# A change to a kernel

A Trainium2 kernel in Tile. Each change is traced through the code before it is run; then its result is given, and at the end why.

## The inputs

From the reference program:

~~~python
D_MODEL = 1024
BATCH = 1
SEQ = 512
DEPTH = 2
GLA_HEADS = 4
GLA_DK = 64
GLA_DV = 128
GLA_RANK = 16
GLA_TAU = 16.0
GLA_CHUNK = 64
DIFF_HEADS = 4
DIFF_DH = 64
DIFF_DV = 2 * DIFF_DH
Q_BLOCK = 128
A_QK = GLA_HEADS * GLA_DK
A_V = GLA_HEADS * GLA_DV
B_QK = DIFF_HEADS * 2 * DIFF_DH
B_V = DIFF_HEADS * DIFF_DV
EVEN_IN = 2 * A_QK + 2 * A_V + GLA_RANK + 2 * B_QK + B_V
EVEN_MIX = A_V + B_V
DIL_PATTERNS = ((128, 1), (512, 4), (2048, 16))
DIL_GROUPS = 3
DIL_HEADS = 4
DIL_DH = 128
ODD_IN = DIL_GROUPS * 3 * DIL_HEADS * DIL_DH
ODD_MIX = DIL_HEADS * DIL_DH
D_FF = 2816
CONV_W = 3
EPS = 1e-6
N_EVEN = (DEPTH + 1) // 2
N_ODD = DEPTH // 2
kernel_name = "hybrid_gla_diffattn_dilated_convffn"
_drawn_inputs = setup_inputs
def setup_inputs(seed: int = 0) -> dict:
    key = jax.random.key(seed)
    ks = iter(jax.random.split(key, 32))
    nrm = lambda shape, scale: jax.random.normal(next(ks), shape, jnp.float32) * scale
    gain = lambda shape: 1.0 + nrm(shape, 0.02)
    return {
        "x": nrm((BATCH, SEQ, D_MODEL), 1.0),
        "norm_mix": gain((DEPTH, D_MODEL)),
        "norm_ffn": gain((DEPTH, D_MODEL)),
        "ev_w_in": nrm((N_EVEN, D_MODEL, EVEN_IN), D_MODEL ** -0.5),
        "ev_w_a2": nrm((N_EVEN, GLA_RANK, A_QK), GLA_RANK ** -0.5),
        "ev_b_a": nrm((N_EVEN, A_QK), 0.1),
        "ev_gla_gain": gain((N_EVEN, GLA_DV)),
        "ev_dq_gain": gain((N_EVEN, DIFF_DH)),
        "ev_dk_gain": gain((N_EVEN, DIFF_DH)),
        "ev_lq1": nrm((N_EVEN, DIFF_DH), 0.1),
        "ev_lk1": nrm((N_EVEN, DIFF_DH), 0.1),
        "ev_lq2": nrm((N_EVEN, DIFF_DH), 0.1),
        "ev_lk2": nrm((N_EVEN, DIFF_DH), 0.1),
        "ev_diff_gain": gain((N_EVEN, DIFF_DV)),
        "ev_w_out": nrm((N_EVEN, EVEN_MIX, D_MODEL), EVEN_MIX ** -0.5),
        "od_w_in": nrm((N_ODD, D_MODEL, ODD_IN), D_MODEL ** -0.5),
        "od_q_gain": gain((N_ODD, DIL_DH)),
        "od_k_gain": gain((N_ODD, DIL_DH)),
        "od_w_out": nrm((N_ODD, ODD_MIX, D_MODEL), ODD_MIX ** -0.5),
        "ffn_w_up": nrm((DEPTH, D_MODEL, 2 * D_FF), D_MODEL ** -0.5),
        "ffn_conv_w": nrm((DEPTH, CONV_W, 1, 2 * D_FF), CONV_W ** -0.5),
        "ffn_conv_b": nrm((DEPTH, 2 * D_FF), 0.01),
        "ffn_w_down": nrm((DEPTH, D_FF, D_MODEL), D_FF ** -0.5),
    }
def setup_inputs(seed=0):
    import zlib
    import numpy as np
    out = dict(_drawn_inputs(seed))
    spreads = {}
    factors = {'norm_ffn': 3.058,
     'ev_b_a': 3.018,
     'ev_gla_gain': 6.433,
     'ev_dq_gain': 4.656,
     'ev_dk_gain': 5.064,
     'ev_lq1': 6.298,
     'ev_lk1': 8.0,
     'ev_diff_gain': 4.884,
     'od_q_gain': 8.0,
     'od_k_gain': 8.0,
     'ffn_conv_b': 6.316,
     'ev_lq2': 8.0,
     'ev_lk2': 8.0}
    for name, (base, spread) in spreads.items():
        noise = np.random.default_rng([zlib.crc32(name.encode()), seed]).standard_normal(out[name].shape)
        drawn = base * np.exp(spread * noise) if base else spread * noise
        out[name] = __import__('jax').numpy.asarray(drawn.astype(out[name].dtype))
    for name, factor in factors.items():
        out[name] = (out[name] * factor).astype(out[name].dtype)
    return out
~~~

## The kernel

This version passes the check below. Parts that the changes do not touch are left out, as marked.

~~~python
import heapq
from contextlib import ExitStack
import numpy as np
import concourse.bass as bass
import concourse.tile as tile
from concourse import mybir
from concourse._compat import with_exitstack
F32 = mybir.dt.float32
F32R = mybir.dt.float32r
BF16 = mybir.dt.bfloat16
I32 = mybir.dt.int32
AF = mybir.ActivationFunctionType
ALU = mybir.AluOpType
AX = mybir.AxisListType
PSUM = bass.MemoryType.PSUM
P = 128
S = 512
D = 1024
DC = D // P
NT = S // P
DFF = 2816
NF = DFF // P
EPS = 1e-6
NEG = -1e30
C_ID, C_LT, C_SM = 0, P, 2 * P
C_KEEP = C_SM + 8
C_E0, C_E1, C_B, C_SU, C_MC, C_MB, C_MD = (C_KEEP + i * P for i in range(7))
C_N = C_MD + P
def constants():
    i = np.arange(P)
    col, row = i[None, :], i[:, None]
    same = (row // 64) == (col // 64)
    c = np.zeros((P, C_N), np.float32)
    c[:, C_ID:C_ID + P] = np.eye(P)
    c[:, C_E0:C_E0 + P] = np.where((col < 64) & (row <= col), -1 / 16, 0)
    c[:, C_E1:C_E1 + P] = np.where(col < 64, np.where((row > col) & (row < 64), 1 / 16, 0),
                                   np.where((row >= 64) & (row <= col), -1 / 16, 0))
    c[:, C_B:C_B + P] = np.where(same & (row <= col), 1 / 16, 0)
    c[:, C_SU:C_SU + P] = np.where(row > col, 1 / 16, 0)
    c[:, C_MC:C_MC + P] = np.where(col > row, NEG, 0)
    c[:, C_MB:C_MB + P] = np.where(col < row, NEG, 0)
    c[:, C_MD:C_MD + P] = np.where((row % 4 == col % 4) & (col <= row), 0, NEG)
    c[:, C_LT:C_LT + P] = np.where(row <= col, 1, 0)
    c[:, C_SM + 0] = 1 / 16
    c[:, C_SM + 1] = np.where(i < 64, 1 / 16, 0)
    c[:, C_SM + 2] = np.where(i < 64, 1, 0)
    c[:, C_SM + 3] = np.where(i < 64, 0.125, 0)
    c[:, C_SM + 4] = np.where(i < 64, 0, 0.125)
    c[:, C_SM + 5] = 1.0
    c[:, C_SM + 6] = EPS
    return c
@with_exitstack
def trunk_kernel(ctx: ExitStack, tc: tile.TileContext, x, norm_mix, norm_ffn, ev_w_in, ev_w_a2, ev_b_a,
# ... lines 54 to 57 left out
    V, A, G, T = nc.vector, nc.scalar, nc.gpsimd, nc.tensor
    per = ctx.enter_context(tc.tile_pool(name="per", bufs=1))
    wp = ctx.enter_context(tc.tile_pool(name="wp", bufs=2))
    sm = ctx.enter_context(tc.tile_pool(name="sm", bufs=4))
    tmp = ctx.enter_context(tc.tile_pool(name="tmp", bufs=2))
    ps = ctx.enter_context(tc.tile_pool(name="ps", bufs=8, space=PSUM))
    dr = ctx.enter_context(tc.tile_pool(name="dr", bufs=1, space=bass.MemoryType.DRAM))
    ctx.enter_context(tc.manual_schedule(engines={T.engine}))
    def bank():
        return ps.tile([P, 512], F32, name="bank")
    LN_EXP = "natural_log_exp_and_others"
    A.preload_act_table_set(LN_EXP)
    cst = per.tile([P, C_KEEP], F32, name="cst")
    A.dma_start(cst[:, C_ID:C_ID + P], consts[:, C_ID:C_ID + P])
    ident = cst[:, C_ID:C_ID + P]
    ones = cst[:, C_SM + 5:C_SM + 6]
    def con(c0, n=P):
        return cst[:, c0:c0 + n]
    SLAB = 1088
    slabs = []
    def add(src, a, b):
        slabs.append((src, a, b))
    def rows(w, r0, nk, c0, n):
        return w[r0:r0 + nk * P, c0:c0 + n].rearrange("(k p) n -> p k n", p=P)
    loaded = []
    def load_next():
        src, a, b = slabs[len(loaded)]
        n = a * b
        raw = wp.tile([P, SLAB], F32, name="raw", bufs=3)
        hi = wp.tile([P, SLAB], F32R, name="hi", bufs=3)
        lo = wp.tile([P, SLAB], F32R, name="lo", bufs=3)
        nc.sync.dma_start(raw[:, :n].rearrange("p (a b) -> p a b", a=a), src)
        for c0 in range(0, n, SLAB):
            c1 = min(n, c0 + SLAB)
            A.activation(hi[:, c0:c1], raw[:, c0:c1], AF.Copy)
            V.tensor_tensor(out=lo[:, c0:c1], in0=raw[:, c0:c1], in1=hi.bitcast(F32)[:, c0:c1], op=ALU.subtract)
        v = [t[:, :n].rearrange("p (a b) -> p a b", a=a) for t in (hi, lo)]
        loaded.append(v)
    used = [0]
    def slab():
        i = used[0]
        used[0] += 1
        while len(loaded) < min(i + 3, len(slabs)):
            load_next()
        return loaded[i]
    w0, w1 = ev_w_in[0], od_w_in[0]
    def add_tok(w, c0, n):
        for k0 in range(0, DC, 2):
            add(rows(w, k0 * P, 2, c0, n), 2, n) if n == 512 else None
        if n != 512:
            for k0 in (0, 4):
                add(rows(w, k0 * P, 4, c0, n), 4, n)
# ... lines 110 to 114 left out
    LEAD = 2
    GROUPS = ((0, 8), (8, 8), (16, 6))
    def add_ffn(i):
        for gi, (f0, n) in enumerate(GROUPS):
            for j in range(f0 + (gi > 0), f0 + n + (gi < 2)):
                for half in (0, DFF):
                    add(rows(ffn_w_up[i], 0, 8, half + j * P, P), 8, P)
            for c in range(DC):
                add(rows(ffn_w_down[i], f0 * P, n, c * P, P), n, P)
# ... lines 124 to 129 left out
    xT = per.tile([P, DC, S], F32, name="xT")
    hhi = per.tile([P, DC, S], F32R, name="hhi")
    hlo = per.tile([P, DC, S], F32R, name="hlo")
    def split(hi, lo, src, gain):
        if gain is None:
            A.activation(hi, src, AF.Copy)
            V.tensor_tensor(out=lo, in0=src, in1=hi.bitcast(F32), op=ALU.subtract)
        else:
            A.activation(hi, src, AF.Copy, scale=gain)
            V.scalar_tensor_tensor(out=lo, in0=src, scalar=gain, in1=hi.bitcast(F32), op0=ALU.mult, op1=ALU.subtract)
    def rsqrt(dst, ss, scale):
        shape = list(dst.shape)
        a = sm.tile(shape, F32, name=f"rs_a{shape[1]}")
        y = sm.tile(shape, F32, name=f"rs_y{shape[1]}")
        u = sm.tile(shape, F32, name=f"rs_u{shape[1]}")
        V.tensor_scalar(a, ss, scale, EPS, ALU.mult, ALU.add)
        A.activation(y, a, AF.Ln)
        A.activation(y, y, AF.Exp, scale=-0.5)
        V.tensor_tensor(out=u, in0=y, in1=y, op=ALU.mult)
        V.scalar_tensor_tensor(out=u, in0=u, scalar=-0.5, in1=a, op0=ALU.mult, op1=ALU.mult)
        V.scalar_tensor_tensor(out=dst, in0=u, scalar=1.5, in1=y, op0=ALU.add, op1=ALU.mult)
    def to_h(c, gain):
        split(hhi[:, c], hlo[:, c], xT[:, c], gain[:, c:c + 1])
    sqacc = [None]
    def sumsq(c, first):
        if first:
            sqacc[0] = per.tile([P, S], F32, name="sqacc", tag="row", bufs=1)
            A.activation(sqacc[0], xT[:, c], AF.Square)
        else:
            sq = tmp.tile([P, S], F32, name="sq")
            A.activation(sq, xT[:, c], AF.Square)
            V.tensor_tensor(out=sqacc[0], in0=sqacc[0], in1=sq, op=ALU.add)
    def rstd_of(cols):
        n = len(cols)
        pb = bank()
        for i, v in enumerate(cols):
            T.matmul(pb[:, i:i + 1], v, ones, start=(i == 0), stop=(i == n - 1))
        r = per.tile([P, n], F32, name=f"rstd{n}", bufs=2)
        rsqrt(r, pb[:, :n], 1.0 / D)
        return r
    def rstd_rows(r):
        pb = bank()
        for t in range(NT):
            T.matmul(pb[:, t * P:(t + 1) * P], r[:, t:t + 1].to_broadcast([P, P]), ident, start=(t == 0), stop=(t == NT - 1))
        bc = per.tile([P, S], F32, name="rstd_bc", tag="row", bufs=1)
        A.activation(bc, pb, AF.Copy)
        return bc
    prm = per.tile([P, 40], F32, name="prm")
# ... lines 178 to 182 left out
    g_dqk = prm[:, 36:37]
    conv = [per.tile([P, 4, 2 * NF], F32, name=f"conv{i}") for i in range(2)]
    lam = per.tile([P, 1], F32, name="lam")
    maskb = per.tile([P, 4, P], BF16, name="maskb")
    bident, b_mc, b_mb, b_md = (maskb[:, i] for i in range(4))
    rstd = per.tile([P, NT], F32, name="rstd4", bufs=2)
    now = [0.0]
    events = []
    count = [0]
    def at(delay, fn, tag):
        count[0] += 1
        heapq.heappush(events, (now[0] + delay, count[0], tag, fn))
    def fire():
        while events and events[0][0] <= now[0]:
            heapq.heappop(events)[3]()
    def pe(us):
        now[0] += us
    def run(steps):
        for us in steps:
            pe(us)
            fire()
    def drain(tag):
        while any(e[2] == tag for e in events):
            e = heapq.heappop(events)
            now[0] = max(now[0], e[0])
            e[3]()
    PASS = 0.216 / 512
    def tok_gemm(n, lhs, evict, before=None):
# ... lines 211 to 226 left out
    def nat(v, t):
        return v[:, t * P:(t + 1) * P]
    def feat_gemm(nk, ncol, rhi, rlo, evict):
        whi, wlo = slab()
        for d in range(ncol // P):
            ps = bank()
            for k in range(nk):
                for j, (w, r) in enumerate(((whi, rhi), (wlo, rhi), (whi, rlo))):
                    T.matmul(ps, w[:, k, d * P:(d + 1) * P], r(k), start=(k == 0 and j == 0),
                             stop=(k == nk - 1 and j == 2))
            evict(d, ps)
            yield 3 * nk * 512 * PASS
    def add_x(d, ps):
        V.tensor_tensor(out=xT[:, d], in0=xT[:, d], in1=ps, op=ALU.add)
    def heads(v, n=4):
        return v.rearrange("p (h d) -> p h d", h=n)
    def norm_scale(src, nh, r=None):
        sq = tmp.tile([P, S], F32, name="sq")
# ... lines 245 to 248 left out
        ss = sm.tile([P, nh], F32, name=f"ss{nh}")
        V.tensor_reduce(out=ss, in_=heads(sq, nh), axis=AX.X, op=ALU.add)
        rr = sm.tile([P, nh], F32, name=f"rr{nh}")
# ... lines 252 to 255 left out
    def transposes(src):
        pt = bank()
        for h in range(4):
            T.transpose(pt[:, h * P:(h + 1) * P], src[:, h * P:(h + 1) * P], ident)
        pe(0.43)
        return heads(pt)
    def qk_evict(dst, gain, nh, r, tag, then=None):
        def f(t, ps):
            rr = norm_scale(ps, nh, r(t))
            qn = tmp.tile([P, S], F32, name="qn", bufs=3)
            V.tensor_tensor(out=heads(qn, nh), in0=heads(ps, nh),
                            in1=rr.unsqueeze(2).to_broadcast([P, nh, 512 // nh]), op=ALU.mult)
            def tr():
                pt = transposes(qn)
                if gain is None:
                    A.activation(dst[:, :, t * P:(t + 1) * P], pt, AF.Copy)
                else:
                    A.activation(dst[:, :, t * P:(t + 1) * P], pt, AF.Copy, scale=gain)
                if then is not None:
                    then(t)
            at(6.5 + t, tr, tag)
        return f
    def scaled(dst, r, c0=0, n=512, then=None):
        def f(t, ps):
            A.activation(dst[:, t, c0:c0 + n], ps[:, :n], AF.Copy, scale=r(t))
            if then is not None:
                then(t)
        return f
    def r0(t):
        return rstd[:, t:t + 1]
    with tc.tile_pool(name="m0", bufs=1) as m0, tc.tile_pool(name="t0", bufs=2) as t0:
        def t8(name, dt=F32):
            return m0.tile([P, 4, 512], dt, name=name, tag="t8", bufs=8)
        def t2(shape, name):
            return t0.tile(shape, F32, name=name, tag="t2", bufs=9)
        xh = [t8(f"xh{i}") for i in range(2)]
        xv = x[0].rearrange("(t p) d -> p t d", p=P)
        rowsa = t2([16, P], "rowsa")
        A.dma_start(rowsa, norm_mix.rearrange("l (c p) -> (l c) p", p=P))
        for i in range(4):
            nc.sync.dma_start(xh[i // 2][:, :, i % 2 * 256:i % 2 * 256 + 256], xv[:, :, i * 256:(i + 1) * 256])
            if i < 3:
                load_next()
        rb, mk, lqk, tr4 = t2([P, P], "rb"), t2([P, 3, P], "mk"), t2([P, 4, 64], "lqk"), t2([P, 4, P], "tr4")
        tri = m0.tile([P, 4, P], F32R, name="tri")
        ct = [t2([2 * NF, 4, P], f"ct{i}") for i in range(2)]
        V.memset(rb, 0.0)
        def load_params():
            L = nc.sync
            L.dma_start(cst[:, P:], consts[:, P:C_KEEP])
            L.dma_start(tr4, consts[:, C_E0:C_MC].rearrange("p (a b) -> p a b", a=4))
            L.dma_start(rb[0:16], norm_ffn.rearrange("l (c p) -> (l c) p", p=P))
            for i, a in enumerate((ev_gla_gain, ev_diff_gain, od_q_gain, od_k_gain)):
                L.dma_start(rb[16 + i:17 + i], a)
            for m in range(2):
                L.dma_start(rb[20:21, 64 * m:64 * m + 64], ev_dq_gain)
                L.dma_start(rb[21:22, 64 * m:64 * m + 64], ev_dk_gain)
            L.dma_start(mk, consts[:, C_MC:].rearrange("p (a b) -> p a b", a=3))
            for i, a in enumerate((ev_lq1, ev_lk1, ev_lq2, ev_lk2)):
                L.dma_start(lqk[:, i], a.to_broadcast([P, 64]))
            for i in range(2):
                L.dma_start(ct[i][:, 0:3], ffn_conv_w[i, :, 0].rearrange("q (c p) -> c q p", p=P))
                L.dma_start(ct[i][:, 3], ffn_conv_b[i].rearrange("(c p) -> c p", p=P))
        def prepare_params():
            pp = bank()
            T.transpose(pp[:, :P], rb, ident)
            pe(0.1)
            V.tensor_copy(prm[:, 16:38], pp[:, :22])
            V.tensor_scalar(prm[:, 34:35], prm[:, 34:35], prm[:, 35:36], float(P) ** -0.5, ALU.mult, ALU.mult)
            V.tensor_scalar(prm[:, 36:37], prm[:, 36:37], prm[:, 37:38], 0.125, ALU.mult, ALU.mult)
            V.tensor_scalar(prm[:, 33:34], prm[:, 33:34], 1.0 - (0.8 - 0.6), None, ALU.mult)
            V.tensor_copy(bident, ident)
            V.tensor_copy(maskb[:, 1:4], mk)
            V.tensor_copy(tri, tr4)
            lp = t2([P, 2, 64], "lp")
            le = t2([P, 2], "le")
            lv = lqk.rearrange("p (m q) d -> p m q d", q=2)
            V.tensor_tensor(out=lp, in0=lv[:, :, 0], in1=lv[:, :, 1], op=ALU.mult)
            V.tensor_reduce(out=le, in_=lp, axis=AX.X, op=ALU.add)
            A.activation(le, le, AF.Exp)
            V.tensor_scalar(lam, le[:, 0:1], le[:, 1:2], 0.8 - 0.6, ALU.subtract, ALU.add)
            for i in range(2):
                pc = bank()
                for q in range(4):
                    T.transpose(pc[:, q * 2 * NF:(q + 1) * 2 * NF], ct[i][:, q], ident[:2 * NF, :2 * NF])
                pe(0.3)
                V.tensor_copy(conv[i].rearrange("p q c -> p (q c)"), pc[:, :8 * NF])
        def first_rstd():
            ss = t2([P, NT, 2], "ss")
            for i in range(2):
                for t in range(NT):
                    junk = tmp.tile([P, S], F32, name="sq")
                    A.activation(junk, xh[i][:, t], AF.Square, accum_out=ss[:, t, i:i + 1])
            sst = t2([P, NT], "sst")
            V.tensor_reduce(out=sst, in_=ss, axis=AX.X, op=ALU.add)
            rsqrt(rstd, sst, 1.0 / D)
        def x_chunks(pair):
            for c in (2 * pair, 2 * pair + 1):
                px = bank()
                for t in range(NT):
                    T.transpose(px[:, t * P:(t + 1) * P], xh[c // 4][:, t, c % 4 * P:c % 4 * P + P], ident)
                pe(0.43)
                split(hhi[:, c], hlo[:, c], px, gmix[0][:, c:c + 1])
                if c % 2:
                    A.activation(xT[:, c], px, AF.Copy)
                else:
                    V.tensor_copy(xT[:, c], px)
# ... lines 363 to 366 left out
        def before(s):
            if s < 3:
                x_chunks(s + 1)
            if s == 2:
                first_rstd()
                load_params()
                at(12.0, prepare_params, "params")
        bv, qT, kT, aqk, ag, ohi, olo, av = (t8("bv"), t8("qT"), t8("kT"), t8("aqk"), t8("ag"), t8("ohi", F32R),
                                             t8("olo", F32R), t8("av"))
        wa2 = m0.tile([32, 256], F32, name="wa2")
# ... lines 377 to 379 left out
        ar = m0.tile([P, NT, 32], F32, name="ar")
        V.memset(ar, 0.0)
        V.memset(ar[:, :, 16:17], 1.0)
        def head_norm(src, n, dst_hi, dst_lo, gain, gate, tag):
            rr = norm_scale(src, 4)
            if gate is not None:
                V.tensor_tensor(out=src, in0=src, in1=gate, op=ALU.mult)
            on = tmp.tile([P, S], F32, name="qn", bufs=3)
            V.tensor_tensor(out=heads(on), in0=heads(src), in1=rr.unsqueeze(2).to_broadcast([P, 4, P]), op=ALU.mult)
            def tr():
                split(dst_hi[:, :, n * P:(n + 1) * P], dst_lo[:, :, n * P:(n + 1) * P], transposes(on), gain)
            at(7.5, tr, tag)
        FILL = 1.2
        def diff_scores(i):
            n, h = divmod(i, 4)
            nk = (n + 1) * P
            pr, zs = [], []
            for m in range(2):
                sc = bank()
                rs = slice(64 * m, 64 * m + 64)
                T.matmul(sc[:, :nk], qT[rs, h, n * P:(n + 1) * P], kT[rs, h, :nk], start=True, stop=False)
                T.matmul(sc[:, n * P:nk], bident, b_mc, start=False, stop=True)
                pe(0.05 + 4 * nk * PASS)
                nm = sm.tile([P, 1], F32, name="nm")
                V.reduce_max(out=nm, in_=sc[:, :nk], axis=AX.X, negate=True)
                p = t2([P, 512], f"p{m}")
                z = sm.tile([P, 1], F32, name=f"z{m}")
                A.activation(p[:, :nk], sc[:, :nk], AF.Exp, bias=nm, accum_out=z)
                V.reciprocal(z, z)
                pr.append(p)
                zs.append(z)
            V.tensor_scalar(zs[1], zs[1], lam, None, ALU.mult)
            V.tensor_scalar(pr[1][:, :nk], pr[1][:, :nk], zs[1], None, ALU.mult)
            V.scalar_tensor_tensor(out=pr[0][:, :nk], in0=pr[0][:, :nk], scalar=zs[0], in1=pr[1][:, :nk],
                                   op0=ALU.mult, op1=ALU.subtract)
            at(5.5, lambda: diff_tr(n, h, pr[0]), "diff")
            if i < 15:
                at(FILL + 0.55 * (n + 1), lambda: diff_scores(i + 1), "diff")
        def diff_tr(n, h, w):
            nk = (n + 1) * P
            pt = bank()
            for j in range(n + 1):
                T.transpose(pt[:, j * P:(j + 1) * P], w[:, j * P:(j + 1) * P], ident)
            pe(0.107 * (n + 1))
            wT = t2([P, 512], "wT")
            A.activation(wT[:, :nk], pt[:, :nk], AF.Copy)
            at(2.5, lambda: diff_pv(n, h, wT), "diff")
        po = {}
        def diff_pv(n, h, wT):
            if h == 0:
                po[n] = bank()
            for j in range(n + 1):
                T.matmul(po[n][:, h * P:(h + 1) * P], wT[:, j * P:(j + 1) * P], bv[:, j, h * P:(h + 1) * P],
                         start=(h == 0 and j == 0), stop=(h == 3 and j == n))
            pe(0.218 * (n + 1))
            if h == 3:
                o = t0.tile([P, 512], F32, name="o")
                A.activation(o, po[n], AF.Copy)
                head_norm(o, n, ohi, olo, g_diff, None, "diff")
                if n == NT - 1:
                    at(0.5, lambda: gla_sums(0), "gla")
        def after_k(t):
            if t == NT - 1:
                at(1.0, lambda: diff_scores(0), "diff")
        la = m0.tile([P, NT, 2, 256], F32R, name="la")
        St = m0.tile([P, 4, P], F32, name="St")
        Ss = m0.tile([P, 4, P], F32, name="Ss")
        scl = m0.tile([P, 4], F32, name="scl")
        V.memset(scl, 1.0)
        ltm = con(C_LT).bitcast(I32)[:, None, :].to_broadcast([P, 4, P])
        def agr_evict(t, ps):
            A.activation(ar[:, t, 0:16], ps[:, 256:272], AF.Copy, scale=r0(t))
            scaled(ag, r0, 256, 256)(t, ps)
            at(1.0, lambda: decay1(t), "gla")
        def decay1(t):
            pt = bank()
            T.transpose(pt[:32, :P], ar[:, t], ident)
            pe(0.1)
            arT = t0.tile([32, P], F32, name="arT", bufs=1)
            V.tensor_copy(arT, pt[:32, :P])
            at(2.0, lambda: decay2(t, arT), "gla")
        def decay2(t, arT):
            py = bank()
            T.matmul(py[:, :256], arT, wa2, start=True, stop=True)
            pe(0.43)
            y = t0.tile([P, 256], F32, name="y", bufs=1)
            e = t0.tile([P, 256], F32, name="e", bufs=1)
            A.activation(y, py[:, :256], AF.Copy)
            V.scalar_tensor_tensor(out=e, in0=y, scalar=-1.0, in1=y, op0=ALU.mult, op1=ALU.min)
            A.activation(e, e, AF.Exp)
            A.activation(e, e, AF.Ln, bias=1.0)
            V.scalar_tensor_tensor(out=y, in0=y, scalar=0.0, in1=e, op0=ALU.min, op1=ALU.subtract)
            split(la[:, t, 0], la[:, t, 1], y, None)
        GTICK = 5.5
        def gla_sums(n):
            pe_, pb = bank(), bank()
            for b, q0 in ((pe_, 0), (pb, 2)):
                for u in range(2):
                    for m in range(2):
                        T.matmul(b[:, u * 256:u * 256 + 256], tri[:, q0 + u], la[:, n, m], start=(u == 0 and m == 0),
                                 stop=(u == 1 and m == 1))
            pe(0.87)
            ee = t2([P, 2, 4, 64], "ee")
            eb = t2([P, 2, 4, 64], "eb")
            A.activation(ee.rearrange("p a h d -> p (a h d)"), pe_, AF.Exp)
            A.activation(eb.rearrange("p a h d -> p (a h d)"), pb, AF.Exp)
            q = heads(aqk[:, n, 0:256])
            k = heads(aqk[:, n, 256:512])
            ks = t2([P, 4, 2, 64], "ks")
            qs = t2([P, 4, 2, 64], "qs")
            V.scalar_tensor_tensor(out=ks[:, :, 0], in0=ee[:, 0], scalar=con(C_SM + 2, 1), in1=k, op0=ALU.mult,
                                   op1=ALU.mult)
            V.tensor_tensor(out=ks[:, :, 1], in0=ee[:, 1], in1=k, op=ALU.mult)
            for u in range(2):
                V.scalar_tensor_tensor(out=qs[:, :, u], in0=eb[:, 0], scalar=con(C_SM + 3 + u, 1), in1=q,
                                       op0=ALU.mult, op1=ALU.mult)
            kd = None
            if n < NT - 1:
                kd = t2([P, 4, 2, 64], "kd")
                for u in range(2):
                    V.tensor_tensor(out=kd[:, :, u], in0=eb[:, 1], in1=k, op=ALU.mult)
            at(5.0, lambda: gla_tr(n, ks, qs, kd), "gla")
            if n < NT - 1:
                at(GTICK, lambda: gla_sums(n + 1), "gla")
        def gla_tr(n, ks, qs, kd):
            ksT = t2([P, 4, P], "ksT")
            qsT = t2([P, 4, P], "qsT")
            A.activation(ksT, transposes(ks.rearrange("p h a d -> p (h a d)")), AF.Copy)
            V.tensor_copy(qsT, transposes(qs.rearrange("p h a d -> p (h a d)")))
            at(3.0, lambda: gla_att(n, ksT, qsT, kd), "gla")
        def gla_att(n, ksT, qsT, kd):
            pa = bank()
            for h in range(4):
                T.matmul(pa[:, h * P:(h + 1) * P], ksT[:, h], qsT[:, h], start=(h == 0), stop=(h == 3))
            pe(0.87)
            att = t2([P, 4, P], "att")
            G.memset(att, 0.0)
            V.copy_predicated(out=att, mask=ltm, data=heads(pa))
            when_landed(lambda: gla_out(n, att, qsT, kd))
        landed = []
        waiting = []
        def when_landed(fn):
            if len(landed) == 2:
                at(3.0, fn, "gla")
            else:
                waiting.append(fn)
        def landing(t):
            if t == NT - 1:
                landed.append(1)
                if len(landed) == 2:
                    for i, fn in enumerate(waiting):
                        at(1.0 + 3 * i, fn, "gla")
        def gla_out(n, att, qsT, kd):
            po = bank()
            for h in range(4):
                hs = slice(h * P, (h + 1) * P)
                T.matmul(po[:, hs], att[:, h], av[:, n, hs], start=(h == 0), stop=(h == 3 and n == 0))
                if n > 0:
                    T.matmul(po[:, hs], qsT[:, h], Ss[:, h], start=False, stop=(h == 3))
            pe(0.87 if n == 0 else 1.75)
            o = t0.tile([P, 512], F32, name="o")
            A.activation(o, po, AF.Copy)
            if n < NT - 1:
                pd = bank()
                for r in (0, 64):
                    for j in range(16):
                        i, h, m = j // 8, j // 2 % 4, j % 2
                        T.matmul(pd[r:r + 64, 8 * i + 2 * h:8 * i + 2 * h + 2],
                                 la.bitcast(F32)[:, n + i, m, 64 * h:64 * h + 64], con(C_SM, 2), start=(j == 0),
                                 stop=(j == 15))
                dd = t0.tile([P, 16], F32, name="dd")
                A.activation(dd, pd[:, :16], AF.Exp)
                V.tensor_copy(scl[64:128, :], dd[64:128, 8:16].rearrange("p (h u) -> p h u", u=2)[:, :, 1])
                pv = bank()
                for h in range(4):
                    hs = slice(h * P, (h + 1) * P)
                    T.matmul(pv[:, hs], kd[:, h], av[:, n, hs], start=(h == 0), stop=(h == 3))
                pe(1.6)
                pvv = heads(pv)
                if n == 0:
                    V.tensor_copy(St, pvv)
                else:
                    for h in range(4):
                        V.scalar_tensor_tensor(out=St[:, h], in0=St[:, h], scalar=dd[:, 2 * h:2 * h + 1],
                                               in1=pvv[:, h], op0=ALU.mult, op1=ALU.add)
                for h in range(4):
                    V.tensor_scalar(Ss[:, h], St[:, h], scl[:, h:h + 1], None, ALU.mult)
            head_norm(o, n, oahi, oalo, g_gla, ag[:, n], "gla")
        def agr1_evict(t, ps):
            scaled(ag, r0, 0, 256)(t, ps)
            if t == NT - 1:
                A.activation(ag.rearrange("p t d -> p (t d)"), ag.rearrange("p t d -> p (t d)"), AF.Silu)
                A.preload_act_table_set(LN_EXP)
            landing(t)
# ... lines 574 to 584 left out
                def ev(d, ps, c0=c0, half=half):
                    add_x(c0 + d, ps)
                    if half == 1:
                        to_h(c0 + d, gffn[0])
                        sumsq(c0 + d, c0 + d == 0)
                run(feat_gemm(4, 256, lambda k: hi[:, k], lambda k: lo[:, k], ev))
    def ffn(i, done):
        with tc.tile_pool(name=f"f{i}", bufs=2) as fp:
            def up(j):
                whi, wlo = slab()
                ps = bank()
                for kc in range(DC):
                    for m, (w, r) in enumerate(((whi, hhi), (wlo, hhi), (whi, hlo))):
                        T.matmul(ps, w[:, kc], r[:, kc], start=(kc == 0 and m == 0),
                                 stop=(kc == DC - 1 and m == 2))
                pe(3 * DC * 512 * PASS)
                return ps
            def conv3(ps, j, name):
                u = fp.tile([P, S], F32, name="u" + name)
                c = fp.tile([P, S], F32, name="c" + name)
                V.tensor_tensor(out=u, in0=ps, in1=bc, op=ALU.mult)
                cw = [conv[i][:, q, j:j + 1] for q in range(4)]
                A.activation(c, u, AF.Identity, bias=cw[3], scale=cw[2])
                V.scalar_tensor_tensor(out=c[:, 1:], in0=u[:, :S - 1], scalar=cw[1], in1=c[:, 1:], op0=ALU.mult,
                                       op1=ALU.add)
                V.scalar_tensor_tensor(out=c[:, 2:], in0=u[:, :S - 2], scalar=cw[0], in1=c[:, 2:], op0=ALU.mult,
                                       op1=ALU.add)
                return c
            ghi, glo = {}, {}
            def gate(j, pg, pv):
                cg = conv3(pg, j, "g")
                cv = conv3(pv, NF + j, "v")
                silu = A.activation(cg, cg, AF.Silu)
                if j == NF - 1:
                    tc.keep_in_program_order(A.preload_act_table_set(LN_EXP))
                V.tensor_tensor(out=cv, in0=cg, in1=cv, op=ALU.mult)
                ghi[j] = fp.tile([P, S], F32R, name="ghi", bufs=10)
                glo[j] = fp.tile([P, S], F32R, name="glo", bufs=10)
                split(ghi[j], glo[j], cv, None)
            def chunk(j):
                pg = up(j)
                gate(j, pg, up(NF + j))
                fire()
# ... lines 628 to 630 left out
                def part(c, w, ps, ks):
                    for k in ks:
                        for m, (a, b) in enumerate(((w[0], ghi), (w[1], ghi), (w[0], glo))):
                            T.matmul(ps, a[:, k], b[f0 + k], start=(k == 0 and m == 0), stop=(k == n - 1 and m == 2))
                    pe(3 * len(ks) * 512 * PASS)
                def end(c, ps):
                    add_x(c, ps)
                    if last:
                        done(c)
# ... lines 640 to 664 left out
    def done0(c):
        to_h(c, gmix[1])
        sumsq(c, c == 0)
    ffn(0, done0)
    def v1(v, t):
        return v.rearrange("p (l r) -> p r l", r=4)[:, t]
    views = (nat, v1, v1)
    rs8 = [None]
    def make_rs8(s):
        if s == 2:
            rs8[0] = rstd_of([views[g](sqacc[0], t) for g in range(2) for t in range(NT)])
    def rs1(g, t):
        i = min(g, 1) * NT + t
        return rs8[0][:, i:i + 1]
    with tc.tile_pool(name="m1", bufs=1) as m1:
        def t8(name, dt=F32):
            return m1.tile([P, 4, 512], dt, name=name, tag="t8", bufs=4)
        st0 = m1.tile([P, NT, 2, 4], F32, name="st0")
        st12 = m1.tile([P, NT, 2, 2, 4], F32, name="st12")
        st = [st0, st12[:, :, 0], st12[:, :, 1]]
        PR = [m1.tile([P, 4, 7, P], F32, name="PR0")] + [m1.tile([P, 4, NT, P], F32, name=f"PR{g}") for g in (1, 2)]
        vts = [m1.tile([P, NT, 512], F32, name=f"vt{g}") for g in range(3)]
        fac = []
        weighed = set()
        def probs(dst, sc, g, t, h):
            nm = sm.tile([P, 1], F32, name="nm")
            V.reduce_max(out=nm, in_=sc, axis=AX.X, negate=True)
            V.tensor_scalar(st[g][:, t, 0, h:h + 1], nm, -1.0, None, ALU.mult)
            A.activation(dst, sc, AF.Exp, bias=nm, accum_out=st[g][:, t, 1, h:h + 1])
        def scores(g, t, q, k):
            ts = slice(t * P, (t + 1) * P)
            if g == 0:
                nk = P if t == 0 else 2 * P
                for hp in range(2):
                    sc = bank()
                    for h in range(2):
                        o = h * 256
                        T.matmul(sc[:, o:o + nk], q[:, 2 * hp + h, ts], k[:, 2 * hp + h, (t + 1) * P - nk:(t + 1) * P],
                                 start=(h == 0), stop=False)
                        T.matmul(sc[:, o + nk - P:o + nk], bident, b_mc, start=False, stop=(h == 1 and t == 0))
                        if t > 0:
                            T.matmul(sc[:, o:o + P], bident, b_mb, start=False, stop=(h == 1))
                    pe(0.2 + 8 * nk * PASS)
                    for h in range(2):
                        b0 = max(0, 2 * t - 1)
                        dst = PR[0][:, 2 * hp + h, b0:b0 + nk // P].rearrange("p b k -> p (b k)")
                        probs(dst, sc[:, h * 256:h * 256 + nk], 0, t, 2 * hp + h)
            else:
                sc = bank()
                for h in range(4):
                    hs = slice(h * P, (h + 1) * P)
                    T.matmul(sc[:, hs], q[:, h, ts], k[:, h, ts], start=(h == 0), stop=False)
                    T.matmul(sc[:, hs], bident, b_mc if g == 1 else b_md, start=False, stop=(h == 3))
                pe(1.1)
                for h in range(4):
                    probs(PR[g][:, h, t], sc[:, h * P:(h + 1) * P], g, t, h)
            if t < NT - 1:
                at(5.0, lambda: scores(g, t + 1, q, k), "scores")
            elif g == 2:
                factors()
        def factors():
            by_tok = "(t p) c -> p t c"
            by_res = "(l r) c -> l r c"
            d12 = dr.tile([S, 16], F32, name="d12")
            s12 = m1.tile([P, NT, 2, 2, 4], F32, name="s12")
            G.dma_start(d12.rearrange(by_res, r=4), st12.rearrange("p t g a h -> p t (g a h)"))
            G.dma_start(s12.rearrange("p t g a h -> p t (g a h)"), d12.rearrange(by_tok, p=P))
            sn = [st[0], s12[:, :, 0], s12[:, :, 1]]
            mx = m1.tile([P, NT, 4], F32, name="mx")
            V.tensor_tensor(out=mx, in0=sn[0][:, :, 0], in1=sn[1][:, :, 0], op=ALU.max)
            V.tensor_tensor(out=mx, in0=mx, in1=sn[2][:, :, 0], op=ALU.max)
            eg = m1.tile([P, 3, NT, 4], F32, name="eg")
            ef = m1.tile([P, NT, 2, 4], F32, name="ef")
            for g in range(3):
                V.tensor_tensor(out=eg[:, g], in0=sn[g][:, :, 0], in1=mx, op=ALU.subtract)
            A.activation(eg.rearrange("p g t h -> p (g t h)"), eg.rearrange("p g t h -> p (g t h)"), AF.Exp)
            den = m1.tile([P, NT, 4], F32, name="den")
            dt = m1.tile([P, NT, 4], F32, name="dt")
            V.tensor_tensor(out=den, in0=eg[:, 0], in1=sn[0][:, :, 1], op=ALU.mult)
            for g in (1, 2):
                V.tensor_tensor(out=dt, in0=eg[:, g], in1=sn[g][:, :, 1], op=ALU.mult)
                V.tensor_tensor(out=den, in0=den, in1=dt, op=ALU.add)
            V.reciprocal(den, den)
            V.tensor_tensor(out=eg[:, 0], in0=eg[:, 0], in1=den, op=ALU.mult)
            for g in (1, 2):
                V.tensor_tensor(out=ef[:, :, g - 1], in0=eg[:, g], in1=den, op=ALU.mult)
            e12 = dr.tile([S, 8], F32, name="e12")
            f12 = m1.tile([P, NT, 2, 4], F32, name="f12")
# ... lines 753 to 762 left out
            def tr():
                for b0 in range(0, nb, 4):
                    n = min(4, nb - b0)
                    pt = bank()
                    for b in range(n):
                        T.transpose(pt[:, b * P:(b + 1) * P], PR[g][:, h, b0 + b], ident)
                    pe(0.107 * n)
                    A.activation(PR[g][:, h, b0:b0 + n].rearrange("p b k -> p (b k)"), pt[:, :n * P], AF.Copy)
                weighed.add((g, h))
            at(1.5, tr, "weigh")
        def pv(groups, h):
            po = bank()
            blocks = [(g, b) for g in groups for b in range(7 if g == 0 else 4)]
            for i, (g, b) in enumerate(blocks):
                t, kb = ((b + 1) // 2, b // 2) if g == 0 else (b, b)
                T.matmul(po[:, t * P:(t + 1) * P], vts[g][:, kb, h * P:(h + 1) * P], PR[g][:, h, b], start=(i == 0),
                         stop=(i == len(blocks) - 1))
            pe(0.218 * len(blocks))
            return po
        def pv12(h):
            if not {(1, h), (2, h)} <= weighed:
                at(2.0, lambda: pv12(h), "pv")
                return
            po = pv((1, 2), h)
            A.activation(oacc[:, h].rearrange("p (l r) -> p r l", r=4), po.rearrange("p (r l) -> p r l", r=4), AF.Copy)
        def after_k(g, q, k):
            def f(t):
                if t == NT - 1:
                    at(1.0, lambda: scores(g, 0, q, k), "scores")
            return f
        for g in range(3):
            q, k = t8("q"), t8("k")
            def r1(t, g=g):
                return rs1(g, t)
            run(tok_gemm(512, views[g], qk_evict(q, g_odd, 4, r1, "scores"), make_rs8 if g == 0 else None))
            run(tok_gemm(512, views[g], qk_evict(k, None, 4, r1, "scores", after_k(g, q, k))))
        oacc = m1.tile([P, 4, S], F32, name="oacc")
# ... lines 800 to 813 left out
            def ev1(d, ps, c0=c0):
                add_x(c0 + d, ps)
                to_h(c0 + d, gffn[1])
                sumsq(c0 + d, c0 + d == 0)
            run(feat_gemm(4, 256, lambda k: o1hi[:, k], lambda k: o1lo[:, k], ev1))
    ov = out[0].rearrange("(t p) d -> p t d", p=P)
    def done1(c):
        def tr():
            pt = bank()
            for t in range(NT):
                T.transpose(pt[:, t * P:(t + 1) * P], xT[:, c, t * P:(t + 1) * P], ident)
            pe(0.43)
            yo = tmp.tile([P, NT, P], F32, name="qn", bufs=3)
            A.activation(yo, pt.rearrange("p (t d) -> p t d", t=NT), AF.Copy)
            A.dma_start(ov[:, :, c * P:(c + 1) * P], yo)
        at(2.0, tr, "out")
    ffn(1, done1)
_INS = ['x', 'norm_mix', 'norm_ffn', 'ev_w_in', 'ev_w_a2', 'ev_b_a', 'ev_gla_gain', 'ev_dq_gain', 'ev_dk_gain',
        'ev_lq1', 'ev_lk1', 'ev_lq2', 'ev_lk2', 'ev_diff_gain', 'ev_w_out', 'od_w_in', 'od_q_gain', 'od_k_gain',
        'od_w_out', 'ffn_w_up', 'ffn_conv_w', 'ffn_conv_b', 'ffn_w_down']
_OUTS = [((1, 512, 1024), 'float32')]
def kernel(**inputs):
# ... lines 836 to 842 left out
    for name in _INS + ['consts']:
        a = constants() if name == 'consts' else _np.ascontiguousarray(inputs[name])
        arrays[f"in_{name}_dram"] = a
        args.append(nc.dram_tensor(f"in_{name}_dram", a.shape, _mybir.dt.from_np(a.dtype), kind="ExternalInput").ap())
    for i, (shape, dtype) in enumerate(_OUTS):
        dt = _mybir.dt.from_np(_np.dtype(dtype))
        args.append(nc.dram_tensor(f"out_{i}_dram", shape, dt, kind="ExternalOutput").ap())
# ... lines 850 to 855 left out
~~~

## The check

Each version is built for the chip and then run in the instruction-level simulator with its race detector on. The run must end, and the outputs must be finite and agree with the reference within bounds. A version can fail by a data race, a semaphore race, a deadlock, NaN or inf, wrong values, a read of memory that it has not written, or a refusal by the build. The simulator fills memory that was never written with NaN and refuses most reads of bytes that still belong to an earlier tile. Tile gives a tile its slot at its first write; tiles of one tag take their slots in the order in which the code first writes them, while other ready work may be reordered; a deadlock over slots is found when the kernel is built.

## Change 1, to the kernel above

~~~diff
--- before.py
+++ after.py
@@ -7,7 +7,6 @@
 from concourse._compat import with_exitstack
 F32 = mybir.dt.float32
 F32R = mybir.dt.float32r
-BF16 = mybir.dt.bfloat16
 I32 = mybir.dt.int32
 AF = mybir.ActivationFunctionType
 ALU = mybir.AluOpType
@@ -24,7 +23,7 @@
 NEG = -1e30
 C_ID, C_LT, C_SM = 0, P, 2 * P
 C_KEEP = C_SM + 8
-C_E0, C_E1, C_B, C_SU, C_MC, C_MB, C_MD = (C_KEEP + i * P for i in range(7))
+C_E0, C_E1, C_B, C_SU, C_W0, C_W1, C_W2, C_MC, C_MB, C_MC2, C_MD = (C_KEEP + i * P for i in range(11))
 C_N = C_MD + P
 def constants():
     i = np.arange(P)
@@ -37,7 +36,7 @@
                                    np.where((row >= 64) & (row <= col), -1 / 16, 0))
     c[:, C_B:C_B + P] = np.where(same & (row <= col), 1 / 16, 0)
     c[:, C_SU:C_SU + P] = np.where(row > col, 1 / 16, 0)
-    c[:, C_MC:C_MC + P] = np.where(col > row, NEG, 0)
+    c[:, C_MC:C_MC + P] = c[:, C_MC2:C_MC2 + P] = np.where(col > row, NEG, 0)
     c[:, C_MB:C_MB + P] = np.where(col < row, NEG, 0)
     c[:, C_MD:C_MD + P] = np.where((row % 4 == col % 4) & (col <= row), 0, NEG)
     c[:, C_LT:C_LT + P] = np.where(row <= col, 1, 0)
@@ -183,8 +182,9 @@
     g_dqk = prm[:, 36:37]
     conv = [per.tile([P, 4, 2 * NF], F32, name=f"conv{i}") for i in range(2)]
     lam = per.tile([P, 1], F32, name="lam")
-    maskb = per.tile([P, 4, P], BF16, name="maskb")
-    bident, b_mc, b_mb, b_md = (maskb[:, i] for i in range(4))
+    def masked(out, sc, mask, nm):
+        V.tensor_tensor_reduce(out=out, in0=sc, in1=mask, scale=-1.0, scalar=3e38, op0=ALU.add, op1=ALU.min,
+                               accum_out=nm)
     rstd = per.tile([P, NT], F32, name="rstd4", bufs=2)
     now = [0.0]
     events = []
@@ -296,21 +296,22 @@
             nc.sync.dma_start(xh[i // 2][:, :, i % 2 * 256:i % 2 * 256 + 256], xv[:, :, i * 256:(i + 1) * 256])
             if i < 3:
                 load_next()
-        rb, mk, lqk, tr4 = t2([P, P], "rb"), t2([P, 3, P], "mk"), t2([P, 4, 64], "lqk"), t2([P, 4, P], "tr4")
+        rb, lqk, tr4 = t2([P, P], "rb"), t2([P, 4, 64], "lqk"), t2([P, 4, P], "tr4")
+        wide = m0.tile([P, 4 * P], F32, name="wide")
         tri = m0.tile([P, 4, P], F32R, name="tri")
         ct = [t2([2 * NF, 4, P], f"ct{i}") for i in range(2)]
         V.memset(rb, 0.0)
         def load_params():
             L = nc.sync
             L.dma_start(cst[:, P:], consts[:, P:C_KEEP])
-            L.dma_start(tr4, consts[:, C_E0:C_MC].rearrange("p (a b) -> p a b", a=4))
+            L.dma_start(tr4, consts[:, C_E0:C_W0].rearrange("p (a b) -> p a b", a=4))
             L.dma_start(rb[0:16], norm_ffn.rearrange("l (c p) -> (l c) p", p=P))
             for i, a in enumerate((ev_gla_gain, ev_diff_gain, od_q_gain, od_k_gain)):
                 L.dma_start(rb[16 + i:17 + i], a)
             for m in range(2):
                 L.dma_start(rb[20:21, 64 * m:64 * m + 64], ev_dq_gain)
                 L.dma_start(rb[21:22, 64 * m:64 * m + 64], ev_dk_gain)
-            L.dma_start(mk, consts[:, C_MC:].rearrange("p (a b) -> p a b", a=3))
+            L.dma_start(wide, consts[:, C_W0:C_MC + P])
             for i, a in enumerate((ev_lq1, ev_lk1, ev_lq2, ev_lk2)):
                 L.dma_start(lqk[:, i], a.to_broadcast([P, 64]))
             for i in range(2):
@@ -324,8 +325,6 @@
             V.tensor_scalar(prm[:, 34:35], prm[:, 34:35], prm[:, 35:36], float(P) ** -0.5, ALU.mult, ALU.mult)
             V.tensor_scalar(prm[:, 36:37], prm[:, 36:37], prm[:, 37:38], 0.125, ALU.mult, ALU.mult)
             V.tensor_scalar(prm[:, 33:34], prm[:, 33:34], 1.0 - (0.8 - 0.6), None, ALU.mult)
-            V.tensor_copy(bident, ident)
-            V.tensor_copy(maskb[:, 1:4], mk)
             V.tensor_copy(tri, tr4)
             lp = t2([P, 2, 64], "lp")
             le = t2([P, 2], "le")
@@ -397,14 +396,13 @@
             for m in range(2):
                 sc = bank()
                 rs = slice(64 * m, 64 * m + 64)
-                T.matmul(sc[:, :nk], qT[rs, h, n * P:(n + 1) * P], kT[rs, h, :nk], start=True, stop=False)
-                T.matmul(sc[:, n * P:nk], bident, b_mc, start=False, stop=True)
-                pe(0.05 + 4 * nk * PASS)
+                T.matmul(sc[:, :nk], qT[rs, h, n * P:(n + 1) * P], kT[rs, h, :nk], start=True, stop=True)
+                pe(4 * nk * PASS)
                 nm = sm.tile([P, 1], F32, name="nm")
-                V.reduce_max(out=nm, in_=sc[:, :nk], axis=AX.X, negate=True)
                 p = t2([P, 512], f"p{m}")
+                masked(p[:, :nk], sc[:, :nk], wide[:, 4 * P - nk:], nm)
                 z = sm.tile([P, 1], F32, name=f"z{m}")
-                A.activation(p[:, :nk], sc[:, :nk], AF.Exp, bias=nm, accum_out=z)
+                A.activation(p[:, :nk], p[:, :nk], AF.Exp, bias=nm, scale=-1.0, accum_out=z)
                 V.reciprocal(z, z)
                 pr.append(p)
                 zs.append(z)
@@ -442,6 +440,7 @@
             if t == NT - 1:
                 at(1.0, lambda: diff_scores(0), "diff")
         la = m0.tile([P, NT, 2, 256], F32R, name="la")
+        dd = m0.tile([P, NT, 8], F32, name="dd")
         St = m0.tile([P, 4, P], F32, name="St")
         Ss = m0.tile([P, 4, P], F32, name="Ss")
         scl = m0.tile([P, 4], F32, name="scl")
@@ -462,14 +461,24 @@
             py = bank()
             T.matmul(py[:, :256], arT, wa2, start=True, stop=True)
             pe(0.43)
-            y = t0.tile([P, 256], F32, name="y", bufs=1)
-            e = t0.tile([P, 256], F32, name="e", bufs=1)
+            ye = t2([P, 2, 256], "ye")
+            y, e = ye[:, 0], ye[:, 1]
             A.activation(y, py[:, :256], AF.Copy)
             V.scalar_tensor_tensor(out=e, in0=y, scalar=-1.0, in1=y, op0=ALU.mult, op1=ALU.min)
             A.activation(e, e, AF.Exp)
             A.activation(e, e, AF.Ln, bias=1.0)
-            V.scalar_tensor_tensor(out=y, in0=y, scalar=0.0, in1=e, op0=ALU.min, op1=ALU.subtract)
-            split(la[:, t, 0], la[:, t, 1], y, None)
+            y2 = t2([P, 4, 2, 64], "y2")
+            for u in range(2):
+                V.scalar_tensor_tensor(out=y2[:, :, u], in0=heads(y), scalar=0.0, in1=heads(e), op0=ALU.min,
+                                       op1=ALU.subtract)
+            split(heads(la[:, t, 0]), heads(la[:, t, 1]), y2[:, :, 0], None)
+            at(4.0, lambda: decay3(t, y2), "gla")
+        def decay3(t, y2):
+            pd = bank()
+            for h in range(4):
+                T.matmul(pd[:, 2 * h:2 * h + 2], y2[:, h], con(C_SM, 2), start=(h == 0), stop=(h == 3))
+            pe(0.3)
+            A.activation(dd[:, t], pd[:, :8], AF.Exp)
         GTICK = 5.5
         def gla_sums(n):
             pe_, pb = bank(), bank()
@@ -540,16 +549,7 @@
             o = t0.tile([P, 512], F32, name="o")
             A.activation(o, po, AF.Copy)
             if n < NT - 1:
-                pd = bank()
-                for r in (0, 64):
-                    for j in range(16):
-                        i, h, m = j // 8, j // 2 % 4, j % 2
-                        T.matmul(pd[r:r + 64, 8 * i + 2 * h:8 * i + 2 * h + 2],
-                                 la.bitcast(F32)[:, n + i, m, 64 * h:64 * h + 64], con(C_SM, 2), start=(j == 0),
-                                 stop=(j == 15))
-                dd = t0.tile([P, 16], F32, name="dd")
-                A.activation(dd, pd[:, :16], AF.Exp)
-                V.tensor_copy(scl[64:128, :], dd[64:128, 8:16].rearrange("p (h u) -> p h u", u=2)[:, :, 1])
+                V.tensor_copy(scl[64:128, :], dd[64:128, n + 1].rearrange("p (h u) -> p h u", u=2)[:, :, 1])
                 pv = bank()
                 for h in range(4):
                     hs = slice(h * P, (h + 1) * P)
@@ -560,7 +560,7 @@
                     V.tensor_copy(St, pvv)
                 else:
                     for h in range(4):
-                        V.scalar_tensor_tensor(out=St[:, h], in0=St[:, h], scalar=dd[:, 2 * h:2 * h + 1],
+                        V.scalar_tensor_tensor(out=St[:, h], in0=St[:, h], scalar=dd[:, n, 2 * h:2 * h + 1],
                                                in1=pvv[:, h], op0=ALU.mult, op1=ALU.add)
                 for h in range(4):
                     V.tensor_scalar(Ss[:, h], St[:, h], scl[:, h:h + 1], None, ALU.mult)
@@ -682,15 +682,18 @@
         st0 = m1.tile([P, NT, 2, 4], F32, name="st0")
         st12 = m1.tile([P, NT, 2, 2, 4], F32, name="st12")
         st = [st0, st12[:, :, 0], st12[:, :, 1]]
+        masks = m1.tile([P, 3, P], F32, name="masks")
+        nc.sync.dma_start(masks, consts[:, C_MB:].rearrange("p (a b) -> p a b", a=3))
         PR = [m1.tile([P, 4, 7, P], F32, name="PR0")] + [m1.tile([P, 4, NT, P], F32, name=f"PR{g}") for g in (1, 2)]
         vts = [m1.tile([P, NT, 512], F32, name=f"vt{g}") for g in range(3)]
         fac = []
         weighed = set()
         def probs(dst, sc, g, t, h):
-            nm = sm.tile([P, 1], F32, name="nm")
-            V.reduce_max(out=nm, in_=sc, axis=AX.X, negate=True)
-            V.tensor_scalar(st[g][:, t, 0, h:h + 1], nm, -1.0, None, ALU.mult)
-            A.activation(dst, sc, AF.Exp, bias=nm, accum_out=st[g][:, t, 1, h:h + 1])
+            nk = sc.shape[1]
+            m = masks[:, 2] if g == 2 else masks[:, 2 - nk // P:2].rearrange("p a b -> p (a b)")
+            nm = st[g][:, t, 0, h:h + 1]
+            masked(dst, sc, m, nm)
+            A.activation(dst, dst, AF.Exp, bias=nm, scale=-1.0, accum_out=st[g][:, t, 1, h:h + 1])
         def scores(g, t, q, k):
             ts = slice(t * P, (t + 1) * P)
             if g == 0:
@@ -700,11 +703,8 @@
                     for h in range(2):
                         o = h * 256
                         T.matmul(sc[:, o:o + nk], q[:, 2 * hp + h, ts], k[:, 2 * hp + h, (t + 1) * P - nk:(t + 1) * P],
-                                 start=(h == 0), stop=False)
-                        T.matmul(sc[:, o + nk - P:o + nk], bident, b_mc, start=False, stop=(h == 1 and t == 0))
-                        if t > 0:
-                            T.matmul(sc[:, o:o + P], bident, b_mb, start=False, stop=(h == 1))
-                    pe(0.2 + 8 * nk * PASS)
+                                 start=(h == 0), stop=(h == 1))
+                    pe(8 * nk * PASS)
                     for h in range(2):
                         b0 = max(0, 2 * t - 1)
                         dst = PR[0][:, 2 * hp + h, b0:b0 + nk // P].rearrange("p b k -> p (b k)")
@@ -713,9 +713,8 @@
                 sc = bank()
                 for h in range(4):
                     hs = slice(h * P, (h + 1) * P)
-                    T.matmul(sc[:, hs], q[:, h, ts], k[:, h, ts], start=(h == 0), stop=False)
-                    T.matmul(sc[:, hs], bident, b_mc if g == 1 else b_md, start=False, stop=(h == 3))
-                pe(1.1)
+                    T.matmul(sc[:, hs], q[:, h, ts], k[:, h, ts], start=(h == 0), stop=(h == 3))
+                pe(0.87)
                 for h in range(4):
                     probs(PR[g][:, h, t], sc[:, h * P:(h + 1) * P], g, t, h)
             if t < NT - 1:
@@ -731,12 +730,12 @@
             G.dma_start(s12.rearrange("p t g a h -> p t (g a h)"), d12.rearrange(by_tok, p=P))
             sn = [st[0], s12[:, :, 0], s12[:, :, 1]]
             mx = m1.tile([P, NT, 4], F32, name="mx")
-            V.tensor_tensor(out=mx, in0=sn[0][:, :, 0], in1=sn[1][:, :, 0], op=ALU.max)
-            V.tensor_tensor(out=mx, in0=mx, in1=sn[2][:, :, 0], op=ALU.max)
+            V.tensor_tensor(out=mx, in0=sn[0][:, :, 0], in1=sn[1][:, :, 0], op=ALU.min)
+            V.tensor_tensor(out=mx, in0=mx, in1=sn[2][:, :, 0], op=ALU.min)
             eg = m1.tile([P, 3, NT, 4], F32, name="eg")
             ef = m1.tile([P, NT, 2, 4], F32, name="ef")
             for g in range(3):
-                V.tensor_tensor(out=eg[:, g], in0=sn[g][:, :, 0], in1=mx, op=ALU.subtract)
+                V.tensor_tensor(out=eg[:, g], in0=mx, in1=sn[g][:, :, 0], op=ALU.subtract)
             A.activation(eg.rearrange("p g t h -> p (g t h)"), eg.rearrange("p g t h -> p (g t h)"), AF.Exp)
             den = m1.tile([P, NT, 4], F32, name="den")
             dt = m1.tile([P, NT, 4], F32, name="dt")
~~~

### Trace

1. The diff, in order.
- The `BF16` name goes. The constants grow from 7 to 11 blocks: `C_W0..C_W2` are inserted, `C_MC2` is added, and `C_MC` and `C_MC2` are filled alike.
- `maskb`, `bident` and `b_*` leave pool `per`. `masked()` is added, a `tensor_tensor_reduce` on the Vector engine.
- `mk` (tag `t2`) becomes `wide` [P,512] in `m0`. The `tr4` slice now ends at `C_W0`.
- `prepare_params` loses two copies.
- `diff_scores` drops the mask matmul. It writes `p` through `masked`, then runs Exp in place.
- `dd` becomes `m0` [P,4,8]. `y` and `e` become `ye` on tag `t2`, and `y2` joins `t2`. `decay3` is new and takes a bank.
- `gla_out` drops its 32 small matmuls and reads `dd[:, n]` and `dd[:, n + 1]`.
- `m1` gains `masks` [P,3,P]. `probs` and the maxima in `factors` change sign convention, and `scores` drops its mask matmuls.

2. Constants. The tuple holds E0, E1, B, SU, W0, W1, W2, MC, MB, MC2, MD, which is 11 names for `range(11)`. `C_E0:C_W0` is 4·128 columns, matching `a=4`. `C_W0:C_MC + P` is three zero blocks (from `np.zeros`) plus MC, 512 columns, matching `wide`. `C_MB:` is MB, MC2, MD, 384 columns, matching `a=3`. All the widths agree.

3. The mask slice in `diff_scores`. For n=0, nk=128 and `wide[:, 384:]` is MC alone. For n=1, nk=256: 128 zeros, then MC. For n=3, nk=512: the whole tile. The removed matmul added MC at `n * P:nk`, the same last block. The score matmul now has start=True and stop=True and is the only writer of its bank, so no bit state is inherited.

4. Does the sign survive? With the scale applied to the sum, `masked` gives out = -(sc + mask), and its minimum with 3e38 is -max, which goes to `nm`. Masked elements become about +1e30, below 3e38. The next line computes exp(-1.0 * out + nm) = exp(sc + mask - max), with masked terms 0. `z` is accumulated as before. The diagonal is never masked, so the maximum is finite. The reading holds if the instruction multiplies by `scale` before the reduction, and the code's `scale=-1.0` together with `ALU.min` fits only that. The Trainium skill does not say how this instruction orders them.

5. Operand legality of `masked`. `in0` is PSUM, `in1` is SBUF, and `out` and `accum_out` are SBUF. There is one PSUM tensor input, which the Trainium skill's PSUM page allows (two would make the second read as zeros). All tensors are F32 and start at partition 0. The two inputs are not both in SBUF, so the cross-quadrant hazard does not apply. The Exp reads and writes the same elements in place, and its bias is a [P,1] tile. Tile orders Vector write to Scalar read across engines.

6. Who writes `wide` before the first read? `load_params` runs in `before(2)` of the gemm that is given `before`. `diff_scores(0)` is queued by `after_k` at t=3, after the K gemm. That K comes later is inferred from qT being evicted with a gain that `prepare_params` produces; the call lines are left out. `con(C_SM, 2)` comes from the same `load_params`.

7. `decay2` shapes. `ye[:, 0]` is [P,256] and `heads` gives [P,4,64], matching `y2[:, :, u]`. Both copies u=0,1 are written, so all 512 elements of `y2` exist. `split` reads `y2[:, :, 0]` into `heads(la[:, t, 0])`, the same columns 64h+d as before.

8. `decay3`. `y2[:, h]` is [P,2,64], 128 stationary columns 64u+d, the form `kd[:, h]` already has. The moving operand is [P,2]. Output is `pd[:, 2h:2h + 2]`, with start only at h=0. The Trainium skill's PSUM page says that clears the bits over the bank and the quadrants written. M=128 covers all four quadrants, so h=1..3 overwrite disjoint columns. Eight columns are written and eight read.

9. Equality with the old values. The old `pd` at partition r+d, column 8i+2h+u, held the sum over tokens of la[n+i] times column u. The new `dd[64a+d, t, 2h+u]` holds the Exp of the same sum for chunk t, with `y2` in place of hi+lo. `scl` reads `dd[64:128, n + 1]` odd columns, formerly columns 8:16 odd. `St` reads `dd[:, n, 2h]`, formerly `dd[:, 2h]`. The last n is 2, so n+1=3 is inside the tile.

10. Is `dd[:, n + 1]` written before `gla_out(n)` in program order? `gla_out(n)` comes at least 5+3+3=11 µs after `gla_sums(n)`. `gla_sums(n+1)` comes 5.5 µs after `gla_sums(n)` and already needs `la[:, n + 1]` from `decay2(n+1)`. `decay3(n+1)` follows that by 4 µs, so by about 9.5 µs at the latest. In addition `gla_sums(0)` waits for all 16 diff items. The event order closes it. Exact event times depend on `tok_gemm`'s yields, partly left out.

11. Do the `t2` slots still suffice? The tag has 9, and `y2` stays live 4 µs until a PE read in fixed order. Taking a 272-wide gemm in two slabs, evictions come every 4·3·272·PASS ≈ 1.4 µs, so about three `y2` overlap. One `ye` is short-lived. The diff chain ticks at FILL+0.55(n+1) plus its own PE time, near 3 to 4.5 µs for n=1,2. It holds about two `p0` (5.5 µs), one `p1` and one `wT`. The total is near 8 of 9. A shortage alone only delays a Vector or Scalar write. A cycle also needs the holder's read to depend on the delayed tile, for example through a PE instruction earlier in the fixed order. This is tight, and no printed line exceeds the count.

12. Correction to step 11: if diff were still at n=0, ticks would be near 2.2 µs and the count one or two higher. The aqk gemm seems to precede agr, from the `t8` list bv, qT, kT, aqk, ag. It costs about 21 µs, which moves diff past n=0. The gemm order itself is left out.

13. SBUF. While m0 is open, `per` loses 1024 bytes. `y` and `e` free 2048 and the old `dd` two times 64. `wide` adds 2048 and the new `dd` 128. The net is 1024 bytes smaller. While m1 is open, `masks` adds 1536 against 1024 freed, a net +512. The printed large tiles there come to roughly 200 KiB, below the about 208 usable. The lines that form the o1 tiles are left out.

14. `probs`. For g=0, t=0: nk=128 and `masks[:, 1:2]` is MC2. For t≥1, nk=256 and `masks[:, 0:2]` is MB then MC2; the removed matmuls put `b_mb` at o:o+P and `b_mc` at the end, the same order. g=1 takes MC2 and g=2 takes `masks[:, 2]` = MD. In the g=0 bank, h=0 starts and h=1 writes disjoint columns 256.. with clear bits. For g=1,2 the four heads follow the same rule.

15. `factors`. `st[..., 0, h]` now holds -m_g. The minimum over g is -M, and `eg` = mx - sn = m_g - M, as before. Both DRAM passes only move the values. Hidden lines of `factors` and `weigh` print no use of the old sign.

16. The `masks` DMA on the sync queue may wait for memory of the closed pools. Their last readers are traced earlier, and the slabs those need were queued earlier. No cycle follows. Nothing printed still names `BF16`, `bident` or `b_mc`; the omitted lines are not guessed at.

17. Forecast. No certain fault was met. The riskiest new access is `y2` on the shared `t2` tag, held to about 8 live tiles by the spacing of `at(4.0, lambda: decay3(t, y2), "gla")`. Next is the scale order in `tensor_tensor_reduce`, which agrees with `scale=-1.0` in the Exp. A pass is expected, and a slot deadlock is the main alternative.

Verdict before the run: it passes the check (chance of passing: 81 in 100).

### Result

The version passed the check.

## Why change 1 passed

A near version was refused by the build:

~~~text
ValueError: Not enough space for pool "t0" with 24.5 kb per partition, max_allocated=0 in MemoryType.SB. There was 23.59375 kb per partition left
  Pool allocated at kernel.py:286
  line 850, in kernel: trunk_kernel(tc, *args)
~~~

From that version to this one:

~~~diff
--- before.py
+++ after.py
@@ -462,6 +462,6 @@
             T.matmul(py[:, :256], arT, wa2, start=True, stop=True)
             pe(0.43)
-            y = t0.tile([P, 256], F32, name="y", bufs=1)
-            e = t0.tile([P, 256], F32, name="e", bufs=1)
+            ye = t2([P, 2, 256], "ye")
+            y, e = ye[:, 0], ye[:, 1]
             A.activation(y, py[:, :256], AF.Copy)
             V.scalar_tensor_tensor(out=e, in0=y, scalar=-1.0, in1=y, op0=ALU.mult, op1=ALU.min)
~~~

The place most likely to break was SBUF space while `m0` and `t0` are open. The lines that keep it right are `ye = t2([P, 2, 256], "ye")` and `y, e = ye[:, 0], ye[:, 1]`.

Per partition, `t0` in the near version holds nine `t2` slots of 2048 bytes (18 KiB), two `o` (4 KiB), `arT` (0.5 KiB), and `y` and `e` (1 KiB each). That is 24.5 KiB, the message's figure, against 23.59375 KiB left.

With `y` and `e` placed in one 2048-byte `t2` tile, the tag keeps nine slots and the pool falls to 22.5 KiB, leaving 1.09375 KiB. The rule comes from the message, that a pool must fit what is left, and from the code's sizes.

The kernel before the change also kept `y` and `e`. There `wide` (2 KiB) was absent and `maskb` took 1 KiB. Counting `dd` too, `t0` needed 24.625 KiB of 24.71875.

The values hold as well. `masked` negates score plus mask, and Exp uses `scale=-1.0`. `factors` turns max into min and swaps the subtraction.

On a chip. No chip run of this version is shown, and a pass in the simulator leaves that open.

The trace in hindsight. The forecast was right. Step 13 decided the space risk: its net of 1024 bytes smaller recounts correctly. It did not compare `t0` with the space left, and step 17 named slots and scale order as the main risks instead.

Step 10 is false in the sum 5+3+3 behind "at least 5+3+3=11 µs": a function in `waiting` is queued by `at(1.0 + 3 * i, fn, "gla")`, so the queued delays sum to only 5+3+1=9 µs. Without the `pe` time between them, which the step did not count, that is below its own 9.5 µs, so the comparison as written does not close the order.

The pass settles the scale order in the simulator, the `dd` order and the `t2` slots. Steps 6, 10, 11, 12, 15 and 16 rested partly on left-out lines or estimates.

To carry over. When a change adds a wide tile to one pool in a nearly full SBUF, sum slots times largest tile over the tags of every pool open with it. Check whether moving small scratch tiles onto an existing tag brings the total back under what is left.
